# A change to a kernel

A Trainium2 kernel in Tile for eight cores. Each change is traced through the code before it is run; then its result is given, and at the end why.

## The inputs

From the reference program:

~~~python
D_MODEL = 1024
BATCH = 1
SEQ = 1024
DEPTH = 2
N_META = 16
BLOCK = 128
WINDOW = 128
A_HEADS = 8
A_KV_HEADS = 2
A_HEAD_DIM = 64
A_WIDTH = A_HEADS * A_HEAD_DIM
B_HEADS = 8
B_NOPE_DIM = 64
B_ROPE_DIM = 32
B_V_DIM = 64
B_WIDTH = B_HEADS * B_V_DIM
Q_LORA_RANK = 256
KV_LORA_RANK = 128
MIX_WIDTH = A_WIDTH + B_WIDTH
IN_SIZES = (A_WIDTH, A_KV_HEADS * A_HEAD_DIM, A_KV_HEADS * A_HEAD_DIM, A_WIDTH,
            Q_LORA_RANK, KV_LORA_RANK, B_ROPE_DIM, B_WIDTH)
IN_WIDTH = 2 * A_WIDTH + 2 * A_KV_HEADS * A_HEAD_DIM + Q_LORA_RANK + KV_LORA_RANK + B_ROPE_DIM + B_WIDTH
N_BUCKETS = 32
MAX_DISTANCE = 128
ROPE_THETA = 10000.0
EPS = 1e-6
kernel_name = "hymba_swa_mla_hybrid_encoder"
_drawn_inputs = setup_float32
def setup_float32(seed: int = 0) -> dict:
    key = jax.random.key(0)
    ks = jax.random.split(key, 16)
    f32 = jnp.float32
    nrm = lambda k, s, sc: jax.random.normal(k, s, f32) * sc
    gain = lambda k, s: 1.0 + 0.1 * jax.random.normal(k, s, f32)
    return {
        "x": nrm(ks[0], (BATCH, SEQ, D_MODEL), 1.0),
        "meta_tokens": nrm(ks[1], (N_META, D_MODEL), 1.0),
        "rel_bias_table": nrm(ks[2], (N_BUCKETS, A_HEADS), 0.5),
        "norm_in": gain(ks[3], (DEPTH, D_MODEL)),
        "w_in": nrm(ks[4], (DEPTH, D_MODEL, IN_WIDTH), D_MODEL ** -0.5),
        "sink_a": nrm(ks[5], (DEPTH, A_HEADS), 0.5),
        "norm_q_lat": gain(ks[6], (DEPTH, Q_LORA_RANK)),
        "w_uq": nrm(ks[7], (DEPTH, Q_LORA_RANK, B_HEADS * (B_NOPE_DIM + B_ROPE_DIM)), Q_LORA_RANK ** -0.5),
        "norm_kv_lat": gain(ks[8], (DEPTH, KV_LORA_RANK)),
        "w_ukv": nrm(ks[9], (DEPTH, KV_LORA_RANK, B_HEADS * (B_NOPE_DIM + B_V_DIM)), KV_LORA_RANK ** -0.5),
        "norm_out_a": gain(ks[10], (DEPTH, A_WIDTH)),
        "norm_out_b": gain(ks[11], (DEPTH, B_WIDTH)),
        "w_out": nrm(ks[12], (DEPTH, MIX_WIDTH, D_MODEL), MIX_WIDTH ** -0.5),
        "norm_final": gain(ks[13], (D_MODEL,)),
    }
def setup_float32(seed=0):
    import zlib
    import numpy as np
    out = dict(_drawn_inputs(seed))
    spreads = {}
    factors = {'sink_a': 8.0}
    for name, (base, spread) in spreads.items():
        noise = np.random.default_rng([zlib.crc32(name.encode()), seed]).standard_normal(out[name].shape)
        drawn = base * np.exp(spread * noise) if base else spread * noise
        out[name] = __import__('jax').numpy.asarray(drawn.astype(out[name].dtype))
    for name, factor in factors.items():
        out[name] = (out[name] * factor).astype(out[name].dtype)
    return out
def setup_inputs():
    return {k: jnp.asarray(v).astype(jnp.bfloat16) for k, v in setup_float32(0).items()}
~~~

## The kernel

This version passes the check below. Parts that the changes do not touch are left out, as marked.

~~~python
import numpy as np
import ml_dtypes
import concourse.bass as bass
from concourse import mybir
BF = mybir.dt.bfloat16
F32 = mybir.dt.float32
AF = mybir.ActivationFunctionType
OP = mybir.AluOpType
AX = mybir.AxisListType
ALL = [list(range(8))]
EPS = 1e-6
CORES = ("core_a", "core_b", "hbm")
NEG = -30000.0
SEG2 = 400
SEG3 = SEG2 + 511
NVEC = SEG3 + 256
BUCKET_STARTS = [0, 1, 2, 3, 4, 5, 6, 7, 8, 12, 16, 23, 32, 46, 64, 91]
def input_shard_spec():
    return {
        "x": (None, CORES, None),
        "meta_tokens": (CORES, None),
        "w_uq": (None, None, CORES),
        "w_ukv": (None, None, CORES),
    }
def _bucket(rel):
    n = abs(rel)
    b = max(i for i, s in enumerate(BUCKET_STARTS) if n >= s)
    return b + (16 if rel > 0 else 0)
def _onehot():
    m = np.zeros((33, NVEC), np.float32)
    for x in range(SEG2):
        m[_bucket(x - SEG2), x] = 1.0
    for x in range(511):
        rel = x - 255
        if abs(rel) <= 128:
            m[_bucket(rel), SEG2 + x] = 1.0
        else:
            m[32, SEG2 + x] = 1.0
    m[32, SEG3:] = 1.0
    return m.astype(ml_dtypes.bfloat16)
def _perms():
    m = np.zeros((128, 264), np.float32)
    m[:, 0:128] = np.eye(128)
    m[:, 128:256] = np.fliplr(np.eye(128))
    for p in range(8):
        m[p, 256 + (p ^ 1)] = 1.0
    return m.astype(ml_dtypes.bfloat16)
def _rope(scale):
    half = 16
    freqs = (10000.0 ** (-np.arange(half, dtype=np.float32) / half)).astype(np.float32)
    pos = np.zeros((8, 130), np.float32)
    for r in range(8):
        pos[r, :128] = 16 + 128 * r + np.arange(128)
        pos[r, 128:] = 2 * r + np.arange(2)
    ang = pos.reshape(1, -1) * freqs[:, None]
    c, s = np.cos(ang), np.sin(ang)
    return (np.concatenate([c, c, -s, s], 0) * scale).astype(np.float32)
def kernel(tc, ins, outs):
    nc = tc.nc
    out = outs[0]
    from contextlib import ExitStack
    with ExitStack() as ctx:
        cst = ctx.enter_context(tc.sbuf_pool(name="cst", bufs=1))
        wk = ctx.enter_context(tc.sbuf_pool(name="wk", bufs=2))
        w1 = ctx.enter_context(tc.sbuf_pool(name="w1", bufs=1))
        wop = ctx.enter_context(tc.sbuf_pool(name="wop", bufs=2))
        wcp = ctx.enter_context(tc.sbuf_pool(name="wcp", bufs=4))
        sm = ctx.enter_context(tc.sbuf_pool(name="sm", bufs=4))
        psp = ctx.enter_context(tc.psum_pool(name="psp", bufs=2))
        drp = ctx.enter_context(tc.tile_pool(name="drp", bufs=1, space=bass.MemoryType.DRAM))
        ctx.enter_context(tc.manual_schedule())
        def PS(tag):
            return psp.tile([128, 512], F32, name=tag, tag=tag)
        nc.scalar.preload_act_table_set("natural_log_exp_and_others")
        def open_layer():
            b = {}
            b["G1"] = w1.tile([128, 8, 390], BF, name="G1", tag="G1")
            b["KA"] = KA0
            b["YR"] = w1.tile([128, 8, 64], BF, name="YR", tag="YR")
            b["YBm"] = w1.tile([64, 8, 2], BF, name="YBm", tag="YBm")
            cm = tc.collective(replica_groups=ALL, shared_outs=[b["G1"][:], b["KA"][64:96], KV[:, 1:9], b["YR"][:], b["YBm"][:]], sems=4)
            b["cm"] = cm
            b["cc"] = cm.__enter__()
            return b
        KV = cst.tile([128, 10, 260], BF, name="KV")
        KA0 = cst.tile([128, 8, 130], BF, name="KA0")
# ... lines 87 to 92 left out
        cid = cst.tile([128, 264], BF, name="cid")
        nc.sync.dma_start(out=cid[:], in_=ident_d[:, :])
        ident, flip, swap2 = cid[:, 0:128], cid[:, 128:256], cid[:, 256:264]
        gr = cst.tile([16, 128], BF, name="gr")
        nc.sync.dma_start(out=gr[:], in_=ins["norm_in"].rearrange("l (k p) -> (l k) p", p=128))
        x_sb = w1.tile([128, 1024], BF, name="x_sb", tag="z")
        nc.sync.dma_start(out=x_sb[:], in_=ins["x"][0])
        m_sb = w1.tile([2, 1024], BF, name="m_sb", tag="gate")
# ... lines 101 to 104 left out
        def load_a(l):
            w = ins["w_in"][l].rearrange("(k p) c -> p k c", p=128)
            wA[l] = cst.tile([128, 8, 448], BF, name=f"wA{l}")
            dmas["A", l] = [eng.dma_start(out=wA[l][:, 0:4, 0:416], in_=w[:, 0:4, 1280:1696]),
                            eng.dma_start(out=wA[l][:, 4:8, 0:416], in_=w[:, 4:8, 1280:1696])]
        def swap_a(l):
            nc.gpsimd.tensor_copy(wA[l][:, :, 416:432], wA[l][:, :, 400:416])
            nc.gpsimd.tensor_copy(wA[l][:, :, 432:448], wA[l][:, :, 384:400])
        def load_x(l, store, key, c0, c1, nm):
            w = ins["w_in"][l].rearrange("(k p) c -> p k c", p=128)
            store[l] = (cst.tile([128, 8, c1 - c0], BF, name=f"{nm}{l}") if key == "B" else
                        wcp.tile([128, 8, 512], BF, name=f"{nm}{l}", tag="wcde"))
            dmas[key, l] = [eng.dma_start(out=store[l][:, 0:4], in_=w[:, 0:4, c0:c1]),
                            eng.dma_start(out=store[l][:, 4:8], in_=w[:, 4:8, c0:c1])]
        def load_o(l):
            w = ins["w_out"][l].rearrange("(e p) d -> p e d", p=128)
            wO[l] = wop.tile([128, 8, 1024], BF, name=f"wO{l}", tag="wO")
            dmas["O", l] = [eng.dma_start(out=wO[l][:, 2 * i:2 * i + 2], in_=w[:, 2 * i:2 * i + 2]) for i in range(4)]
        def after(insts, other):
            for i in insts:
                tc.add_manual_dep(i.ins, other.ins.name,
                                  mybir.DependencyInfo(mybir.DependencyClass.Sync, mybir.DependencyReason.DATA),
                                  reason="keep the DMA queues clear for an exchange")
        load_a(0)
        pid_s = nc.sync.partition_id()
        ropek = cst.tile([128, 130], F32, name="ropek")
# ... lines 131 to 133 left out
        wuq_raw = cst.tile([128, 2, 2, 96], BF, name="wuq_raw")
        wukv_raw = cst.tile([128, 2, 128], BF, name="wukv_raw")
        nc.sync.dma_start(out=wukv_raw[:], in_=ins["w_ukv"].rearrange("l p c -> p l c"))
        nc.sync.dma_start(out=wuq_raw[:], in_=ins["w_uq"].rearrange("l (k p) c -> p l k c", p=128))
        ropeq = cst.tile([128, 8, 130], F32, name="ropeq")
        nc.sync.dma_start(out=ropeq[64:128], in_=ropeq_d[:, :].rearrange("p (r t) -> p r t", r=8))
        oneh = w1.tile([33, NVEC], BF, name="oneh", tag="ez")
        nc.sync.dma_start(out=oneh[:], in_=oneh_d[:, :])
        load_x(0, wC, "C", 0, 512, "wC")
        gr2 = cst.tile([22, 128], BF, name="gr2")
        for nm, r0, r1 in (("norm_q_lat", 0, 4), ("norm_kv_lat", 4, 6), ("norm_out_a", 6, 14), ("norm_out_b", 14, 22)):
            nc.gpsimd.dma_start(out=gr2[r0:r1, :], in_=ins[nm].rearrange("l (k p) -> (l k) p", p=128))
        tab = cst.tile([33, 8], BF, name="tab")
        nc.vector.memset(tab[32:33, :], NEG)
        nc.gpsimd.dma_start(out=tab[0:32, :], in_=ins["rel_bias_table"][:, :])
        snk_b = cst.tile([128, 2, 8], BF, name="snk_b")
        snkm_b = cst.tile([8, 2, 2], BF, name="snkm_b")
# ... lines 151 to 157 left out
        ones = cst.tile([128, 128], BF, name="ones")
        twos = cst.tile([128, 128], BF, name="twos")
        nc.vector.memset(ones[:], 1.0)
        warm = w1.tile([128, 512], BF, name="warm", tag="P")
        nc.vector.memset(warm[:], 0.5)
        nc.vector.memset(KA0[96:97], 1.0)
        def warm_up(n):
            for _ in range(n):
                ps = PS("pv")
                nc.tensor.matmul(ps[:, :], lhsT=ones[:], rhs=warm[:], start=True, stop=True)
        warm_up(8)
        nc.vector.memset(twos[:], 2.0)
        gin_t = cst.tile([128, 16], F32, name="gin_t")
        gps = PS("pa")
        nc.tensor.matmul(gps[:, 0:16], lhsT=gr[:], rhs=ident[0:16, 0:16], start=True, stop=True)
        nc.vector.tensor_copy(gin_t[:], gps[:, 0:16])
        gin = gin_t[:, :].rearrange("p (l k) -> p l k", l=2)
        h0 = cst.tile([128, 8, 130], F32, name="h0")
        u0 = wk.tile([128, 8, 130], BF, name="u", tag="u")
        sq0 = w1.tile([128, 8, 130], BF, name="sq", tag="sq")
        for gi, g0 in enumerate((0, 3, 6)):
            n = min(3, 8 - g0)
            ps = PS("nat" if gi < 2 else "ps")
            for k in range(g0, g0 + n):
                o = (k - g0) * 130
                nc.tensor.matmul(ps[:, o:o + 128], lhsT=x_sb[:, k * 128:(k + 1) * 128], rhs=ident, start=True, stop=True)
            for k in range(g0, g0 + n):
                o = (k - g0) * 130
                nc.tensor.matmul(ps[:, o + 128:o + 130], lhsT=m_sb[0:2, k * 128:(k + 1) * 128], rhs=ident[0:2, 0:2],
                                 start=True, stop=True)
            p3 = ps[:, 0:n * 130].rearrange("p (a t) -> p a t", t=130)
            nc.scalar.copy(h0[:, g0:g0 + n, :], p3)
            nc.vector.tensor_tensor(u0[:, g0:g0 + n, :], h0[:, g0:g0 + n, :], gin[:, 0, g0:g0 + n].unsqueeze(2).broadcast_to([128, n, 130]), op=OP.mult)
        for g0 in (0, 4):
            nc.scalar.activation(sq0[:, g0:g0 + 4, :], h0[:, g0:g0 + 4, :], AF.Square)
        nc.gpsimd.memset(KV[:, 0, :], 0.0)
        nc.gpsimd.memset(KV[:, 9, :], 0.0)
        KMt = cst.tile([128, 128], BF, name="KMt")
        nc.gpsimd.memset(KMt[:], 0.0)
        nc.gpsimd.memset(KMt[96:97, 0:16], 1.0)
        QM = cst.tile([128, 2, 2, 4], BF, name="QM")
        nc.gpsimd.memset(QM[:], 0.0)
        VA = cst.tile([128, 9, 128], BF, name="VA")
        kpad = [[cst.tile([128, 402], BF, name=f"kpad{kv}{par}") for par in range(2)] for kv in range(2)]
# ... lines 202 to 209 left out
        gall = cst.tile([128, 22], F32, name="gall")
        gam = cst.tile([128, 2, 8], BF, name="gam")
        def small_weights():
            g2 = PS("pv")
            nc.tensor.matmul(g2[:, 0:22], lhsT=gr2[:], rhs=ident[0:22, 0:22], start=True, stop=True)
            nc.scalar.copy(gall[:], g2[:, 0:22])
            gq_ = gall[:, 0:4].rearrange("p (l k) -> p l k", l=2)
            for l in range(2):
                wuq[l] = cst.tile([128, 2, 128], BF, name=f"wuq{l}")
                wukv[l] = cst.tile([128, 128], BF, name=f"wukv{l}")
# ... lines 220 to 230 left out
        bias = cst.tile([128, 8, 402], BF, name="bias")
        biasm = cst.tile([8, 2, 146], BF, name="biasm")
        def bias_vec():
            vec_d = drp.tile([8, NVEC], BF, name="vec_d")
            vec = w1.tile([8, NVEC], BF, name="vec", tag="P")
            for i, c0 in enumerate(range(0, NVEC, 512)):
                c1 = min(NVEC, c0 + 512)
                ps = PS("pv")
                nc.tensor.matmul(ps[0:8, 0:c1 - c0], lhsT=tab[:], rhs=oneh[:, c0:c1], start=True, stop=True)
                nc.scalar.copy(vec[:, c0:c1], ps[0:8, 0:c1 - c0])
            return vec_d, vec
        def bias_tables(vec_d, vec):
            d = [nc.sync.dma_start(out=vec_d[:], in_=vec[:])]
            vt = vec_d[:, :].tensor
            def toep(off, np_, width):
                return bass.AP(vt, off, [[1, np_], [NVEC, 8], [1, width]])
            off_prev = (pid_s == 0) * (SEG3 - SEG2) + SEG2
            off_next = (pid_s == 7) * (SEG3 - SEG2 - 256) + (SEG2 + 256)
# ... lines 249 to 253 left out
            for par in range(2):
                for i2 in range(2):
                    off = (SEG2 + 254 + (i2 * 2 + par) * NVEC) - pid_s * 2
                    nc.sync.dma_start(out=biasm[par * 4 + i2 * 2:par * 4 + i2 * 2 + 2, :, 0:144],
                                      in_=bass.AP(vt, off, [[1, 2], [4 * NVEC, 2], [1, 144]]))
            return d
        def rsq(out_ap, in_ap, scale, tmp, eps=EPS):
            nc.scalar.activation(tmp, in_ap, AF.Ln, bias=eps, scale=scale)
            nc.scalar.activation(out_ap, tmp, AF.Exp, scale=-0.5)
        def layer(l, u, sq, last, b, more_pool):
            T = 128 if last else 130
# ... lines 265 to 271 left out
            csq = wk.tile([128, 3, 130], BF, name="csq", tag="csq")
# ... lines 273 to 276 left out
            r = wk.tile([128, 130], F32, name="r", tag="r")
            tmp = wk.tile([128, 130], F32, name="tmp", tag="tmp")
            rsq(r[:], psM[:, 0:130], 1.0 / 1024, tmp[:])
            ee = wk.tile([128, 130], F32, name="ee", tag="ee")
# ... lines 281 to 288 left out
            csr = wk.tile([128, 130], F32, name="csr", tag="csr")
            v = w1.tile([128, 2, 130], F32, name="v", tag="v")
            f = w1.tile([128, 2, 130], F32, name="f", tag="f")
            krt = wk.tile([128, 130], F32, name="krt", tag="krt")
            kr = wk.tile([128, 130], BF, name="kr", tag="kr")
            r8 = wk.tile([128, 130], F32, name="r8", tag="r8")
# ... lines 295 to 300 left out
            mine = w1.tile([128, 3, 130], BF, name="mine", tag="mine")
# ... lines 302 to 315 left out
            mine2 = w1.tile([128, 2, 130], BF, name="mine2", tag="mine2")
# ... lines 317 to 322 left out
            QA = w1.tile([128, 4, 130], BF, name="QA", tag="QA")
# ... lines 324 to 336 left out
            z = w1.tile([128, 8, T], BF, name="z", tag="z")
            ez = w1.tile([128, 8, T], F32, name="ez", tag="ez")
            gate = w1.tile([128, 8, T], BF, name="gate", tag="gate")
            def gates(part):
                w0 = part * 4
                wt = wE[l] if part else wD[l]
                for g0, n in ((w0, 3), (w0 + 3, 1)):
                    ps = PS("pa")
                    for j in range(n):
                        c = (g0 + j) % 4 * 128
                        for k in range(8):
                            nc.tensor.matmul(ps[:, j * T:(j + 1) * T], lhsT=wt[:, k, c:c + 128], rhs=u[:, k, 0:T],
                                             start=(k == 0), stop=(k == 7))
                        if j < n - 1:
                            yield
                    lag.append(lambda ps=ps, g0=g0, n=n: nc.vector.tensor_tensor(
                        z[:, g0:g0 + n, :], ps[:, 0:n * T].rearrange("p (a t) -> p a t", t=T),
                        r[:, 0:T].unsqueeze(1).broadcast_to([128, n, T]), op=OP.mult))
                    yield
                c = slice(w0, w0 + 4)
                lag.append(lambda: nc.vector.tensor_scalar_max(ez[:, c], z[:, c], -80.0))
                yield
                nc.scalar.activation(ez[:, c], ez[:, c], AF.Exp, scale=-1.0)
                yield
                nc.scalar.activation(ez[:, c], ez[:, c], AF.Ln, bias=1.0)
                yield
                nc.scalar.activation(gate[:, c], ez[:, c], AF.Exp, scale=-1.0)
                e = nc.vector if part else nc.gpsimd
                e.tensor_tensor(gate[:, c], gate[:, c], z[:, c], op=OP.mult)
                e.tensor_tensor(gate[:, c], gate[:, c], gam[:, l, c].unsqueeze(2).broadcast_to([128, 4, T]), op=OP.mult)
                yield
            gm = w1.tile([128, 16], BF, name="gm", tag="gm")
            nc.gpsimd.tensor_copy(gm[:].rearrange("p (a t) -> p a t", t=2), G1[:, :, 388:390])
            QB = w1.tile([128, 8, 130], BF, name="QB", tag="QB")
            grp = ((0, 3), (3, 6), (6, 8))
            def prep_k(i):
                s0, s1_ = grp[i]
                n = s1_ - s0
                ps = PS("nat")
                nc.tensor.matmul(ps[:, 0:n * 130], lhsT=wukv[l][:], rhs=G1[:, s0:s1_, 260:390], start=True, stop=True)
                nc.scalar.copy(KA[0:64, s0:s1_, :], ps[0:64, 0:n * 130].rearrange("p (a t) -> p a t", t=130))
            def prep_q(i):
                s0, s1_ = grp[i]
                n = s1_ - s0
                ps = PS("ps")
                for k in range(2):
                    nc.tensor.matmul(ps[:, 0:n * 130], lhsT=wuq[l][:, k, :], rhs=G1[:, s0:s1_, k * 130:(k + 1) * 130],
                                     start=(k == 0), stop=(k == 1))
                p3 = ps[:, 0:n * 130].rearrange("p (a t) -> p a t", t=130)
                nc.scalar.activation(QB[0:64, s0:s1_, :], p3[0:64], AF.Copy, scale=96.0 ** -0.5)
                tq = wk.tile([128, 3, 130], F32, name="tq", tag="tq")
                nc.vector.tensor_tensor(tq[64:128, 0:n], p3[64:128], ropeq[64:128, s0:s1_, :], op=OP.mult)
                nc.vector.tensor_tensor(QB[64:96, s0:s1_, :], tq[64:96, 0:n], tq[96:128, 0:n], op=OP.add)
            def prep_v():
                ps = PS("pa")
                for s in range(8):
                    nc.tensor.matmul(ps[:, s * 64:(s + 1) * 64], lhsT=G1[:, s, 260:388], rhs=wukv[l][:, 64:128], start=True, stop=True)
                nc.scalar.copy(VA[:, 0:8, 0:64], ps[:, 0:512].rearrange("p (a t) -> p a t", t=64))
                ps = PS("pa")
                nc.tensor.matmul(ps[0:16, 0:64], lhsT=gm[:], rhs=wukv[l][:, 64:128], start=True, stop=True)
                nc.scalar.copy(VA[0:16, 8, 0:64], ps[0:16, 0:64])
            mxa = w1.tile([128, 9, 3], F32, name="mxa", tag="mxa")
            nms = {}
            lag = []
            def N(c, i):
                t, hf = 2 * c + i // 2, i % 2
                ps = PS("nat")
                nc.tensor.matmul(ps[:, :], lhsT=QB[0:96, t, 0:128], rhs=KA[0:96, 4 * hf:4 * hf + 4, 0:128], start=True, stop=True)
                nc.vector.reduce_max(mxa[:, t, hf:hf + 1], ps[:, :], axis=AX.X)
                if i == 3 and c > 0:
                    row_max(c)
            def N_meta(t0, t1):
                ps = PS("pa")
                for t in range(t0, t1):
                    nc.tensor.matmul(ps[:, t * 16:(t + 1) * 16], lhsT=QB[0:96, t, 0:128], rhs=KMt[0:96, 0:16], start=True, stop=True)
                nc.vector.reduce_max(mxa[:, t0:t1, 2], ps[:, t0 * 16:t1 * 16].rearrange("p (a t) -> p a t", t=16), axis=AX.X)
            def row_max(c):
                nms[c] = sm.tile([128, 2], BF, name="nm", tag="nm")
                nc.vector.tensor_reduce(nms[c][:], mxa[:, 2 * c:2 * c + 2, :], axis=AX.X, op=OP.max, negate=True)
            def R(c):
                ps = PS("ps")
                for i in range(2):
                    nc.tensor.matmul(ps[:, i * 128:(i + 1) * 128], lhsT=nms[c][:, i:i + 1].broadcast_to([128, 128]), rhs=ident,
                                     start=True, stop=True)
                nc.scalar.copy(QB[96:97, 2 * c:2 * c + 2, 0:128], ps[96:97, 0:256].rearrange("p (a t) -> p a t", t=128))
            prep_k(0)
            prep_q(0)
            prep_k(1)
            prep_k(2)
            nc.gpsimd.tensor_copy(KMt[0:96, 0:16].rearrange("p (a t) -> p a t", t=2), KA[0:96, :, 128:130])
            N(0, 0)
            N(0, 1)
            prep_q(1)
            N(0, 2)
            N(0, 3)
            prep_q(2)
            N_meta(0, 2)
            row_max(0)
            prep_v()
            R(0)
            N(1, 0)
            N(1, 1)
            N_meta(2, 8)
            qm = w1.tile([128, 16], BF, name="qm", tag="qm")
            if not last:
                nc.gpsimd.tensor_copy(qm[0:96].rearrange("p (a t) -> p a t", t=2), QB[0:96, :, 128:130])
            cc.wait_inc(s2, inc2, acquire=[KV[:, 1:9]])
            for kv in range(2):
                src = slice(kv * 64, kv * 64 + 64)
                for par in range(2):
                    dst = slice(par * 64, par * 64 + 64)
                    kp = kpad[kv][par]
# ... lines 449 to 451 left out
            vband = w1.tile([128, 400], BF, name="vband", tag="vband")
            nc.gpsimd.tensor_copy(vband[:, 16:400].rearrange("p (a t) -> p a t", t=128), KV[:, bass.ds(pid_g, 3), 130:258])
            nc.gpsimd.tensor_copy(vband[:, 0:16].rearrange("p (a t) -> p a t", t=2), KV[:, 1:9, 258:260])
            if not last:
                km = [w1.tile([128, 146], BF, name=f"km{kv}", tag=f"km{kv}") for kv in range(2)]
                vm = w1.tile([128, 144], BF, name="vm", tag="vm")
# ... lines 458 to 468 left out
                nc.gpsimd.tensor_copy(biasm[:, :, 144:145], snkm_b[:, l, :].unsqueeze(2))
            else:
                more_pool()
            YN = w1.tile([128, 8, 64], BF, name="YN", tag="YN")
            YTm = w1.tile([64, 8, 2], BF, name="YTm", tag="YTm")
            PTs, pvs = {}, {}
            def S(c, p):
                if p == 0:
                    PTs[c] = wk.tile([128, 9, 256], BF, name="PT", tag="PT")
                ps = PS("ps")
                js = range(2 * p, min(9, 2 * p + 2))
                for i, j in enumerate(js):
                    kk = KA[0:97, j, 0:128] if j < 8 else KMt[0:97, :]
                    nc.tensor.matmul(ps[:, i * 256:(i + 1) * 256], lhsT=kk, rhs=QB[0:97, 2 * c:2 * c + 2, 0:128], start=True, stop=True)
                n = len(js)
                nc.scalar.activation(PTs[c][:, js[0]:js[0] + n, :], ps[:, 0:n * 256].rearrange("p (a t) -> p a t", t=256), AF.Exp)
            def V(c, p):
                if p == 0:
                    pvs[c] = PS("pv")
                for n in range((0, 4, 8, 12, 15)[p], (4, 8, 12, 15, 18)[p]):
                    i, j = n // 9, n % 9
                    nc.tensor.matmul(pvs[c][:, i * 65:i * 65 + 65], lhsT=PTs[c][:, j, i * 128:(i + 1) * 128], rhs=VA[:, j, 0:65],
                                     start=(j == 0), stop=(j == 8))
            def F(c):
                p3 = pvs[c][:, 0:130].rearrange("p (a t) -> p a t", t=65)
                rc = wk.tile([128, 2], F32, name="rc", tag="rc")
                nc.vector.reciprocal(rc[:], p3[:, :, 64])
                return nc.vector.tensor_tensor(YN[:, 2 * c:2 * c + 2, :], p3[:, :, 0:64], rc[:].unsqueeze(2).broadcast_to([128, 2, 64]),
                                               op=OP.mult)
            def b_meta():
                for i in range(3):
                    ps = PS("pa")
                    n = 512 if i < 2 else 16
                    kk = KA[0:96, 4 * i:4 * i + 4, 0:128] if i < 2 else KMt[0:96, 0:16]
                    nc.tensor.matmul(ps[0:16, 0:n], lhsT=qm[0:96], rhs=kk, start=True, stop=True)
                    nc.vector.reduce_max(mxa[0:16, 8, i:i + 1], ps[0:16, 0:n], axis=AX.X)
                    yield
                nm = sm.tile([128, 2], BF, name="nm", tag="nm")
                nc.vector.tensor_reduce(nm[0:16, 0:1], mxa[0:16, 8, :], axis=AX.X, op=OP.max, negate=True)
                ps = PS("pa")
                nc.tensor.matmul(ps[:, 0:16], lhsT=nm[0:16, 0:1].broadcast_to([16, 128]), rhs=ident[0:16, 0:16], start=True, stop=True)
                lag.append(lambda ps=ps: nc.scalar.copy(qm[96:97], ps[96:97, 0:16]))
                yield
                yield
                PTq = w1.tile([128, 9, 16], BF, name="PTq", tag="PTq")
                ps = PS("pa")
                for j in range(9):
                    kk = KA[0:97, j, 0:128] if j < 8 else KMt[0:97, :]
                    nc.tensor.matmul(ps[:, j * 16:(j + 1) * 16], lhsT=kk, rhs=qm[0:97], start=True, stop=True)
                lag.append(lambda ps=ps: nc.scalar.activation(PTq[:], ps[:, 0:144].rearrange("p (a t) -> p a t", t=16), AF.Exp))
                yield
                yield
                po = PS("pa")
                for j in range(9):
                    nc.tensor.matmul(po[:, 0:16], lhsT=VA[:, j, :], rhs=PTq[:, j, :], start=(j == 0), stop=(j == 8))
                def fin_():
                    rq = sm.tile([64, 16], F32, name="rq", tag="rq")
                    nc.scalar.activation(rq[:], po[64:128, 0:16], AF.Ln)
                    nc.scalar.activation(rq[:], rq[:], AF.Exp, scale=-1.0)
                    nc.vector.tensor_tensor(YTm[:], po[0:64, 0:16].rearrange("p (a t) -> p a t", t=2),
                                            rq[:].rearrange("p (a t) -> p a t", t=2), op=OP.mult)
                lag.append(fin_)
                yield
            YA = w1.tile([128, 4, 130], BF, name="YA", tag="YA")
            P = w1.tile([128, 8, 402], BF, name="P", tag="P")
            nmx = w1.tile([128, 8], F32, name="nmx", tag="nmx")
            den = w1.tile([128, 8], F32, name="den", tag="den")
            rden = w1.tile([128, 8], F32, name="rden", tag="rden")
            V2 = w1.tile([100, 4, 2, 2, 64], BF, name="V2", tag="V2")
            PTAs, dgs = {}, {}
            def a_vals():
                ps = PS("pa")
                for i in range(4):
                    nc.tensor.matmul(ps[0:100, i * 128:(i + 1) * 128], lhsT=vband[:, i * 100:(i + 1) * 100], rhs=ident, start=True, stop=True)
                def c_():
                    nc.scalar.copy(V2[:, :, :, 0, :], ps[0:100, :].rearrange("p (a b c) -> p a b c", a=4, b=2))
                    nc.gpsimd.tensor_copy(V2[:, :, :, 1, :], V2[:, :, :, 0, :])
                lag.append(c_)
            def a_logits(h):
                kv = h // 4
                ps = PS("pa")
                nc.tensor.matmul(ps[:, 0:401], lhsT=QA[:, h // 2, 0:128], rhs=kpad[kv][h % 2][:, 0:401], start=True, stop=False)
                nc.tensor.matmul(ps[:, 0:401], lhsT=flip, rhs=bias[:, h, 0:401], start=False, stop=True)
                nc.vector.tensor_reduce(nmx[:, h:h + 1], ps[:, 0:401], axis=AX.X, op=OP.max, negate=True)
                lag.append(lambda: nc.scalar.activation(P[:, h, 0:401], ps[:, 0:401], AF.Exp, bias=nmx[:, h:h + 1],
                                                        accum_out=den[:, h:h + 1]))
            def a_den(kv):
                hs = slice(kv * 4, kv * 4 + 4)
                nc.vector.reciprocal(rden[:, hs], den[:, hs])
                dgs[kv] = wk.tile([128, 4, 128], BF, name="dg", tag="dg")
                nc.gpsimd.tensor_tensor(dgs[kv][:], ident.unsqueeze(1).broadcast_to([128, 4, 128]),
                                        rden[:, hs].unsqueeze(2).broadcast_to([128, 4, 128]), op=OP.mult)
                PTAs[kv] = wk.tile([100, 4, 4, 128], BF, name="PTA", tag="PTA")
            def a_trans(h):
                kv, hh = h // 4, h % 4
                ps = PS("pa")
                for i in range(4):
                    nc.tensor.matmul(ps[0:100, i * 128:(i + 1) * 128], lhsT=P[:, h, i * 100:(i + 1) * 100], rhs=dgs[kv][:, hh, :],
                                     start=True, stop=True)
                eng_copy = nc.scalar.copy if hh % 2 else nc.vector.tensor_copy
                lag.append(lambda: eng_copy(PTAs[kv][:, :, hh, :], ps[0:100, :].rearrange("p (a t) -> p a t", t=128)))
            def a_pv(kv):
                po = PS("pa")
                for i in range(4):
                    nc.tensor.matmul(po[:, :], lhsT=V2[:, i, kv].rearrange("p a b -> p (a b)"), rhs=PTAs[kv][:, i].rearrange("p a t -> p (a t)"),
                                     start=(i == 0), stop=(i == 3))
                po4 = po[:, :].rearrange("p (i e t) -> p i e t", i=2, e=2)
                def c_():
                    for par in range(2):
                        pr = slice(par * 64, par * 64 + 64)
                        nc.vector.tensor_copy(YA[pr, kv * 2:kv * 2 + 2, 0:128], po4[pr, :, par, :])
                lag.append(c_)
            def a_meta():
                VM = w1.tile([72, 2, 2, 2, 64], BF, name="VM", tag="VM")
                ps = PS("pa")
                for i in range(2):
                    nc.tensor.matmul(ps[0:72, i * 128:(i + 1) * 128], lhsT=vm[:, i * 72:(i + 1) * 72], rhs=ident, start=True, stop=True)
                def c1(ps=ps):
                    nc.scalar.copy(VM[:, :, :, 0, :], ps[0:72, 0:256].rearrange("p (a b c) -> p a b c", a=2, b=2))
                    nc.gpsimd.tensor_copy(VM[:, :, :, 1, :], VM[:, :, :, 0, :])
                lag.append(c1)
                yield
                ps = PS("pa")
                for kv in range(2):
                    o = slice(kv * 146, kv * 146 + 145)
                    nc.tensor.matmul(ps[0:8, o], lhsT=QM[:, kv].rearrange("p a b -> p (a b)"), rhs=km[kv][:, 0:145], start=True, stop=False)
                    nc.tensor.matmul(ps[0:8, o], lhsT=swap2[0:8, :], rhs=biasm[:, kv, 0:145], start=False, stop=True)
                nmm = sm.tile([8, 2], F32, name="nmm", tag="nmm")
                dm = sm.tile([8, 2], F32, name="dm", tag="dm")
                nc.vector.tensor_reduce(nmm[:], ps[0:8, 0:292].rearrange("p (a t) -> p a t", t=146)[:, :, 0:145], axis=AX.X, op=OP.max, negate=True)
                Pm = wk.tile([8, 2, 146], BF, name="Pm", tag="Pm")
                def c2(ps=ps):
                    for kv in range(2):
                        nc.scalar.activation(Pm[:, kv, 0:145], ps[0:8, kv * 146:kv * 146 + 145], AF.Exp, bias=nmm[:, kv:kv + 1],
                                             accum_out=dm[:, kv:kv + 1])
                lag.append(c2)
                yield
                yield
                dgm = wk.tile([8, 2, 8], BF, name="dgm", tag="dgm")
                PTm = wk.tile([72, 2, 2, 8], BF, name="PTm", tag="PTm")
                nc.vector.reciprocal(dm[:], dm[:])
                for kv in range(2):
                    nc.vector.tensor_scalar_mul(dgm[:, kv, :], ident[0:8, 0:8], dm[:, kv:kv + 1])
                yield
                ps = PS("pa")
                for kv in range(2):
                    for i in range(2):
                        o = (kv * 2 + i) * 8
                        nc.tensor.matmul(ps[0:72, o:o + 8], lhsT=Pm[:, kv, i * 72:(i + 1) * 72], rhs=dgm[:, kv, :], start=True, stop=True)
                lag.append(lambda ps=ps: nc.vector.tensor_copy(PTm[:], ps[0:72, 0:32].rearrange("p (a b c) -> p a b c", a=2, b=2)))
                yield
                yield
                po = PS("pa")
                for kv in range(2):
                    for i in range(2):
                        nc.tensor.matmul(po[:, kv * 8:kv * 8 + 8], lhsT=VM[:, i, kv].rearrange("p a b -> p (a b)"), rhs=PTm[:, kv, i, :],
                                         start=(i == 0), stop=(i == 1))
                def c3():
                    for kv in range(2):
                        for par in range(2):
                            pr = slice(par * 64, par * 64 + 64)
                            nc.vector.tensor_copy(YA[pr, kv * 2:kv * 2 + 2, 128:130],
                                                  po[pr, kv * 8 + par * 4:kv * 8 + par * 4 + 4].rearrange("p (a t) -> p a t", t=2))
                lag.append(c3)
                yield
            def window():
                for op, h in ((a_vals, None), (a_logits, 0), (a_logits, 1), (a_logits, 2), (a_logits, 3), (a_logits, 4), (a_logits, 5),
                              (a_den, 0), (a_logits, 6), (a_trans, 0), (a_logits, 7), (a_trans, 1), (a_trans, 2), (a_den, 1), (a_trans, 3),
                              (a_trans, 4), (a_pv, 0), (a_trans, 5), (a_trans, 6), (a_trans, 7), (None, None), (a_pv, 1)):
                    if op is None:
                        yield
                    elif h is None:
                        op()
                        yield
                    else:
                        op(h)
                        if op is not a_den:
                            yield
            def both(a, b, wait=0):
                live = [a, b]
                n = 0
                while live:
                    for g in list(live):
                        if g is b and n < wait:
                            continue
                        if next(g, "end") == "end":
                            live.remove(g)
                    n += 1
                    yield
            def then(*gs):
                for g in gs:
                    yield from g
            fill = then(window() if last else both(window(), then(b_meta(), a_meta())), gates(0), gates(1))
            def flush():
                todo = lag[:]
                lag.clear()
                for fn in todo:
                    fn()
            def step(n=1):
                for _ in range(n):
                    flush()
                    end = next(fill, "end")
                return end
            N(1, 2)
            N(1, 3)
            for c in range(5):
                for p in range(5):
                    if c < 4:
                        S(c, p)
                    if c > 0:
                        V(c - 1, p)
                    if c + 2 < 4 and p < 4:
                        N(c + 2, p)
                    if p == 2 and c + 1 < 4:
                        R(c + 1)
                    if 0 < c < 4:
                        step(2 if p % 2 else 1)
                    elif c == 0 and p > 1:
                        step()
                if 0 < c < 4:
                    lag.append(lambda c=c: F(c - 1))
            flush()
            fin = F(3)
            if not last:
                inc4 = cc.remote_dma_broadcast_einops(YBm[:], YTm[:], remote_sem=s4, rearrange="R p S t -> S p R t")
            inc3 = cc.remote_dma_broadcast_einops(YR[:], YN[:], remote_sem=s3, rearrange="R p S f -> S p R f")
            if l == 0:
# ... lines 696 to 698 left out
                load_x(1, wD, "D", 768, 1280, "wD")
                load_x(1, wE, "E", 1696, 2208, "wE")
                after(dmas["C", 1], fin)
            else:
                load_o(1)
                after(dmas["O", 1], sent)
            while step() != "end":
                pass
            flush()
            if not last:
                cc.wait_inc(s4, inc4, acquire=[YBm[:]])
            cc.wait_inc(s3, inc3, acquire=[YR[:]])
            b["cm"].__exit__(None, None, None)
            YG = w1.tile([128, 8, T], BF, name="YG", tag="YG")
            ysq = w1.tile([128, 8, T], BF, name="ysq", tag="ysq")
            ry = w1.tile([128, 2, T], F32, name="ry", tag="ry")
            tmy = w1.tile([128, 2, T], F32, name="tmy", tag="tmy")
            def out_norm(Y, sq_, g, out_, ry_, tmy_, n):
                nc.vector.tensor_tensor(sq_, Y, Y, op=OP.mult)
                nc.vector.tensor_tensor(out_, Y, g, op=OP.mult)
                ps = PS("pa")
                for i in range(4):
                    nc.tensor.matmul(ps[:, 0:n], lhsT=ones[:], rhs=sq_[:, i, :], start=(i == 0), stop=(i == 3))
                rsq(ry_, ps[:, 0:n], 1.0 / 512, tmy_)
                nc.vector.tensor_tensor(out_, out_, ry_.unsqueeze(1).broadcast_to([128, 4, n]), op=OP.mult)
            out_norm(YA[:, :, 0:T], ysq[:, 0:4, :], gate[:, 0:4, :], YG[:, 0:4, :], ry[:, 0, :], tmy[:, 0, :], T)
            def norm_b():
                ssq = sm.tile([128, 1], F32, name="ssq", tag="ssq")
                nc.scalar.activation(ysq[:, 4:8, 0:128], YR[:].rearrange("p (a e) f -> p a (e f)", e=2), AF.Square, accum_out=ssq[:])
                rsq(ssq[:], ssq[:], 1.0 / 512, ssq[:])
                dgb = wk.tile([128, 128], BF, name="dgb", tag="dgb")
                nc.vector.tensor_scalar_mul(dgb[:], ident, ssq[:])
                ps = PS("pa")
                for i in range(4):
                    nc.tensor.matmul(ps[:, i * 128:(i + 1) * 128], lhsT=YR[:, 2 * i:2 * i + 2, :].rearrange("p a f -> p (a f)"), rhs=dgb[:],
                                     start=True, stop=True)
                nc.vector.tensor_tensor(YG[:, 4:8, 0:128], ps[:, :].rearrange("p (a t) -> p a t", t=128), gate[:, 4:8, 0:128], op=OP.mult)
            if not last:
                YBx = w1.tile([128, 4, 2], BF, name="YBx", tag="YBx")
                for par in range(2):
                    nc.gpsimd.tensor_copy(YBx[par * 64:par * 64 + 64], YBm[:].rearrange("p (a e) t -> p a e t", e=2)[:, :, par, :])
                out_norm(YBx[:], ysq[:, 4:8, 128:130], gate[:, 4:8, 128:130], YG[:, 4:8, 128:130], ry[:, 1, 128:130], tmy[:, 1, 128:130], 2)
            return YG, norm_b
        YG, norm_b = layer(0, u0, sq0, False, bufs0, None)
        h1 = cst.tile([128, 8, 130], F32, name="h1")
        u1 = wk.tile([128, 8, 130], BF, name="u", tag="u")
        sq1 = w1.tile([128, 8, 130], BF, name="sq", tag="sq")
        swap_a(1)
        pso = [PS(t) for t in ("nat", "nat", "ps", "ps", "pv", "pv", "pa")]
        for mt in range(7):
            for e in range(4):
                nc.tensor.matmul(pso[mt][:, 0:130], lhsT=wO[0][:, e, mt * 128:(mt + 1) * 128], rhs=YG[:, e, :], start=(e == 0), stop=False)
        norm_b()
        pso.append(PS("pa"))
        for mt in range(8):
            for e in (range(4, 8) if mt < 7 else range(8)):
                nc.tensor.matmul(pso[mt][:, 0:130], lhsT=wO[0][:, e, mt * 128:(mt + 1) * 128], rhs=YG[:, e, :],
                                 start=(mt == 7 and e == 0), stop=(e == 7))
            nc.vector.tensor_tensor(h1[:, mt, :], pso[mt][:, 0:130], h0[:, mt, :], op=OP.add)
            nc.scalar.activation(u1[:, mt, :], h1[:, mt, :], AF.Copy, scale=gin[:, 1, mt:mt + 1])
            nc.scalar.activation(sq1[:, mt, :], h1[:, mt, :], AF.Square)
        bufs1 = open_layer()
        late = {}
        def more_pool():
            late["hb"] = w1.tile([128, 8, 128], BF, name="hb", tag="G1")
            nc.gpsimd.tensor_copy(late["hb"][:], h1[:, :, 0:128])
        YG, norm_b = layer(1, u1, sq1, True, bufs1, more_pool)
        hb = late["hb"]
        gfin = w1.tile([128, 1024], BF, name="gfin", tag="ez")
        gf = ins["norm_final"][:]
        nc.sync.dma_start(out=gfin[:], in_=bass.AP(gf.tensor, gf.offset, [[0, 128], [1, 1024]]))
        pf = [PS("nat"), PS("nat")]
        sq2 = cst.tile([128, 2], F32, name="sq2")
        junk = w1.tile([128, 512], BF, name="junk", tag="VM")
# ... lines 773 to 785 left out
        rf = cst.tile([128, 1], F32, name="rf")
        nc.vector.tensor_tensor(rf[:], sq2[:, 0:1], sq2[:, 1:2], op=OP.add)
        rsq(rf[:], rf[:], 1.0 / 1024, rf[:])
        of = w1.tile([128, 1024], BF, name="of", tag="QB")
# ... lines 790 to 792 left out
        FO = wop.tile([128, 8, 1024], BF, name="FO", tag="wO")
# ... lines 794 to 801 left out
~~~

## The check

Each version is built for the chip and then run in the instruction-level simulator with its race detector on. The run must end, and the outputs must be finite and agree with the reference within bounds. A version can fail by a data race, a semaphore race, a deadlock, NaN or inf, wrong values, a read of memory that it has not written, or a refusal by the build. The simulator fills memory that was never written with NaN and refuses most reads of bytes that still belong to an earlier tile. Tile gives a tile its slot at its first write; tiles of one tag take their slots in the order in which the code first writes them, while other ready work may be reordered; a deadlock over slots is found when the kernel is built.

## Change 1, to the kernel above

~~~diff
--- before.py
+++ after.py
@@ -70,7 +70,7 @@
         drp = ctx.enter_context(tc.tile_pool(name="drp", bufs=1, space=bass.MemoryType.DRAM))
         ctx.enter_context(tc.manual_schedule())
         def PS(tag):
-            return psp.tile([128, 512], F32, name=tag, tag=tag)
+            return psp.tile([128, 512], F32, name=tag, tag=tag, bufs={"pa": 3, "pv": 1}.get(tag, 2))
         nc.scalar.preload_act_table_set("natural_log_exp_and_others")
         def open_layer():
             b = {}
@@ -188,6 +188,7 @@
             p3 = ps[:, 0:n * 130].rearrange("p (a t) -> p a t", t=130)
             nc.scalar.copy(h0[:, g0:g0 + n, :], p3)
             nc.vector.tensor_tensor(u0[:, g0:g0 + n, :], h0[:, g0:g0 + n, :], gin[:, 0, g0:g0 + n].unsqueeze(2).broadcast_to([128, n, 130]), op=OP.mult)
+        warm_up(7)
         for g0 in (0, 4):
             nc.scalar.activation(sq0[:, g0:g0 + 4, :], h0[:, g0:g0 + 4, :], AF.Square)
         nc.gpsimd.memset(KV[:, 0, :], 0.0)
@@ -403,7 +404,7 @@
                 ps = PS("nat")
                 nc.tensor.matmul(ps[:, :], lhsT=QB[0:96, t, 0:128], rhs=KA[0:96, 4 * hf:4 * hf + 4, 0:128], start=True, stop=True)
                 nc.vector.reduce_max(mxa[:, t, hf:hf + 1], ps[:, :], axis=AX.X)
-                if i == 3 and c > 0:
+                if i == 3 and c > 1:
                     row_max(c)
             def N_meta(t0, t1):
                 ps = PS("pa")
@@ -418,28 +419,20 @@
                 for i in range(2):
                     nc.tensor.matmul(ps[:, i * 128:(i + 1) * 128], lhsT=nms[c][:, i:i + 1].broadcast_to([128, 128]), rhs=ident,
                                      start=True, stop=True)
-                nc.scalar.copy(QB[96:97, 2 * c:2 * c + 2, 0:128], ps[96:97, 0:256].rearrange("p (a t) -> p a t", t=128))
+                return lambda: nc.scalar.copy(QB[96:97, 2 * c:2 * c + 2, 0:128], ps[96:97, 0:256].rearrange("p (a t) -> p a t", t=128))
             prep_k(0)
             prep_q(0)
             prep_k(1)
             prep_k(2)
             nc.gpsimd.tensor_copy(KMt[0:96, 0:16].rearrange("p (a t) -> p a t", t=2), KA[0:96, :, 128:130])
-            N(0, 0)
-            N(0, 1)
-            prep_q(1)
-            N(0, 2)
-            N(0, 3)
-            prep_q(2)
+            for i in range(4):
+                N(0, i)
             N_meta(0, 2)
             row_max(0)
+            prep_q(1)
+            R(0)()
             prep_v()
-            R(0)
-            N(1, 0)
-            N(1, 1)
-            N_meta(2, 8)
             qm = w1.tile([128, 16], BF, name="qm", tag="qm")
-            if not last:
-                nc.gpsimd.tensor_copy(qm[0:96].rearrange("p (a t) -> p a t", t=2), QB[0:96, :, 128:130])
             cc.wait_inc(s2, inc2, acquire=[KV[:, 1:9]])
             for kv in range(2):
                 src = slice(kv * 64, kv * 64 + 64)
@@ -505,10 +498,10 @@
                     yield
                 nm = sm.tile([128, 2], BF, name="nm", tag="nm")
                 nc.vector.tensor_reduce(nm[0:16, 0:1], mxa[0:16, 8, :], axis=AX.X, op=OP.max, negate=True)
+                yield
                 ps = PS("pa")
                 nc.tensor.matmul(ps[:, 0:16], lhsT=nm[0:16, 0:1].broadcast_to([16, 128]), rhs=ident[0:16, 0:16], start=True, stop=True)
                 lag.append(lambda ps=ps: nc.scalar.copy(qm[96:97], ps[96:97, 0:16]))
-                yield
                 yield
                 PTq = w1.tile([128, 9, 16], BF, name="PTq", tag="PTq")
                 ps = PS("pa")
@@ -516,7 +509,6 @@
                     kk = KA[0:97, j, 0:128] if j < 8 else KMt[0:97, :]
                     nc.tensor.matmul(ps[:, j * 16:(j + 1) * 16], lhsT=kk, rhs=qm[0:97], start=True, stop=True)
                 lag.append(lambda ps=ps: nc.scalar.activation(PTq[:], ps[:, 0:144].rearrange("p (a t) -> p a t", t=16), AF.Exp))
-                yield
                 yield
                 po = PS("pa")
                 for j in range(9):
@@ -632,8 +624,8 @@
                 lag.append(c3)
                 yield
             def window():
-                for op, h in ((a_vals, None), (a_logits, 0), (a_logits, 1), (a_logits, 2), (a_logits, 3), (a_logits, 4), (a_logits, 5),
-                              (a_den, 0), (a_logits, 6), (a_trans, 0), (a_logits, 7), (a_trans, 1), (a_trans, 2), (a_den, 1), (a_trans, 3),
+                for op, h in ((a_vals, None), (a_logits, 0), (a_logits, 1), (a_logits, 2), (a_logits, 3), (a_logits, 4), (a_den, 0),
+                              (a_logits, 5), (a_logits, 6), (a_logits, 7), (a_trans, 0), (a_trans, 1), (a_den, 1), (a_trans, 2), (a_trans, 3),
                               (a_trans, 4), (a_pv, 0), (a_trans, 5), (a_trans, 6), (a_trans, 7), (None, None), (a_pv, 1)):
                     if op is None:
                         yield
@@ -644,49 +636,58 @@
                         op(h)
                         if op is not a_den:
                             yield
-            def both(a, b, wait=0):
-                live = [a, b]
-                n = 0
-                while live:
-                    for g in list(live):
-                        if g is b and n < wait:
-                            continue
-                        if next(g, "end") == "end":
-                            live.remove(g)
-                    n += 1
-                    yield
             def then(*gs):
                 for g in gs:
                     yield from g
-            fill = then(window() if last else both(window(), then(b_meta(), a_meta())), gates(0), gates(1))
+            fill = then(window(), gates(0), gates(1))
+            metas = iter(()) if last else then(b_meta(), a_meta())
             def flush():
                 todo = lag[:]
                 lag.clear()
                 for fn in todo:
                     fn()
             def step(n=1):
+                flush()
                 for _ in range(n):
-                    flush()
                     end = next(fill, "end")
-                return end
-            N(1, 2)
-            N(1, 3)
+                m = next(metas, "end")
+                return end == "end" and m == "end"
+            row = None
             for c in range(5):
                 for p in range(5):
                     if c < 4:
                         S(c, p)
                     if c > 0:
                         V(c - 1, p)
-                    if c + 2 < 4 and p < 4:
-                        N(c + 2, p)
-                    if p == 2 and c + 1 < 4:
-                        R(c + 1)
+                    if c == 0:
+                        if p == 1 or p == 2:
+                            N(1, 2 * p - 2)
+                            N(1, 2 * p - 1)
+                        if p == 2:
+                            prep_q(2)
+                            if not last:
+                                nc.gpsimd.tensor_copy(qm[0:96].rearrange("p (a t) -> p a t", t=2), QB[0:96, :, 128:130])
+                        if p == 3:
+                            N_meta(2, 8)
+                            row_max(1)
+                        if p > 2:
+                            N(2, 2 * p - 6)
+                            N(2, 2 * p - 5)
+                        if p == 4:
+                            lag.append(R(1))
+                    elif c == 1 and p < 4:
+                        N(3, p)
+                    if 0 < c < 3 and p == 2:
+                        row = R(c + 1)
                     if 0 < c < 4:
                         step(2 if p % 2 else 1)
                     elif c == 0 and p > 1:
                         step()
+                    if row:
+                        lag.append(row)
+                        row = None
                 if 0 < c < 4:
-                    lag.append(lambda c=c: F(c - 1))
+                    F(c - 1)
             flush()
             fin = F(3)
             if not last:
@@ -702,7 +703,7 @@
             else:
                 load_o(1)
                 after(dmas["O", 1], sent)
-            while step() != "end":
+            while not step():
                 pass
             flush()
             if not last:
@@ -744,7 +745,7 @@
         u1 = wk.tile([128, 8, 130], BF, name="u", tag="u")
         sq1 = w1.tile([128, 8, 130], BF, name="sq", tag="sq")
         swap_a(1)
-        pso = [PS(t) for t in ("nat", "nat", "ps", "ps", "pv", "pv", "pa")]
+        pso = [PS(t) for t in ("nat", "nat", "ps", "ps", "pv", "pa", "pa")]
         for mt in range(7):
             for e in range(4):
                 nc.tensor.matmul(pso[mt][:, 0:130], lhsT=wO[0][:, e, mt * 128:(mt + 1) * 128], rhs=YG[:, e, :], start=(e == 0), stop=False)
~~~

### Trace

1. Hunks in order.
 - `PS` passes `bufs`: pa 3, pv 1, nat 2, ps 2.
 - `warm_up(7)` is added after the u0 loop (tag pv, reads `warm`).
 - `N` calls `row_max` only for c > 1.
 - `R` returns its copy as a lambda.
 - The prologue drops `prep_q(2)`, the N(1,·) calls, `N_meta(2, 8)` and the `qm` copy, and runs `prep_v` after `R(0)()`.
 - `b_meta` moves one yield and loses another.
 - The `window` list is reordered.
 - `both` goes; `metas` becomes a second generator. `step` flushes once per call, not once per advance.
 - The c/p loop places the removed work, and F runs directly.
 - The tail loop tests `step()`, and `pso` takes one pv and two pa.

2. Bank count: 3 + 1 + 2 + 2 = 8 banks, each tile [128,512] F32 = 2 KiB. The Trainium skill's PSUM page gives 8 banks of 2 KiB per partition, so the pool fits exactly.

3. Does one pv slot suffice? V(c-1) runs in trip c, and `F(c - 1)` is issued at the end of trip c. The next `pvs[c] = PS("pv")` is written at trip c+1, p=0. For c=1: V(0,0..4), F(0), then V(1,0) at c=2. At c=4, V(3) follows F(2), and F(3) follows the loop. The old lagged F would have come after V(c,0); the direct call removes that. `warm_up`, `g2` and `bias_vec` each use one pv tile at a time. Uses in left-out lines are not visible.

4. `warm_up(7)`: `warm` (tag "P") is memset earlier, and `vec`, the next tile of that tag, is defined later. Its matmuls are start=True into pv, which nobody reads. Closed.

5. Are QB columns written before use? prep_q(0) gives t 0–2, prep_q(1) 3–5, prep_q(2) 6–7. N(0,·) uses t 0,1. At c=0 p=1, N(1,0..1) uses t=2; at p=2, N(1,2..3) uses t=3; prep_q(1) came earlier. `N_meta(2, 8)` at p=3 follows prep_q(2) at p=2. N(2,·) at p=3,4 uses t 4,5. N(3,p) at c=1 uses t 6,7. The `qm` copy at p=2 follows prep_q(2) and precedes the first `step()`, so `b_meta` reads written bytes.

6. Row maxima: row_max(0) follows N(0,·) and N_meta(0,2). row_max(1) at p=3 follows N(1,3) and N_meta(2,8), so all three mxa columns exist. N(2,3) at p=4 calls row_max(2); N(3,3) at c=1 p=3 calls row_max(3).
 Row 96 of QB: R(0)() precedes S(0). R(1) is appended at c=0 p=4 and flushed by the `step()` of that same trip, before S(1,0). R(2) is appended after the step at c=1 p=2 and flushed at p=3. R(3) likewise at c=2, reading nms[3] from c=1. Tag nm: nms0, nms1, nms2, b_meta's nm, then nms3 over nms0, already used by R(0).

7. ps slots with a lagged R copy: at c=1, S(1,2), R(2), S(1,3). S(1,3) takes the slot of S(1,2), whose exp is already issued; the R(2) copy flushes next, before S(1,4). Two slots hold.

8. Does one flush per `step(2)` leave a reader ahead of its lagged writer? Advances: 1 a_vals, 2–6 L0–L4, 7 den0+L5, 8 L6, 9 L7, 10 T0, 11 T1, 12 den1+T2, 13 T3, 14 T4, 15 pv0, 16 T5, 17 T6, 18 T7, 19 none, 20 pv1, 21–24 gates(0).
 Calls: c=0 gives 1, 2, 3. c=1 gives 4 | 5,6 | 7 | 8,9 | 10. c=2 gives 11 | 12,13 | 14 | 15,16 | 17. c=3 gives 18 | 19,20 | 21 | 22,23 | 24.
 den0 in call 7 needs L3 (advance 5), flushed as that call starts. den1 in 12 needs L7 (advance 9), flushed at call 10. pv0 in 15 needs T3 (advance 13), flushed at call 14. pv1 in 20 needs T7 (advance 18), flushed at the start of call 19,20. In gates the lagged max is advance 25 and the Exp is 26; both fall in the one-advance tail, with a flush between.

9. Metas, one per step. m1–m3 are the maxima, m4 `nm`, m5 the matmul with the lagged qm[96]. m6 reads qm[0:97] after the next flush. m7 reads PTq after its flush. m8 lags VM. m9 makes the logits and lags the exp writing `dm`. m10 flushes that exp, and m11 takes the reciprocal. m12 lags PTm and m14 reads it; c3 is flushed at c=3 p=1. YTm is written at m8's flush, before its broadcast.

10. pa slots: a step holds at most two fill tiles plus one meta tile, for instance L3, L4 and m5 at c=1 p=1. The next step flushes all readers first, so three suffice. N_meta at c=0 p=3 meets one lagged tile, a_vals. For pso, two pa stay open, norm_b's tile is the third, and pso[7] is first written after mt=5, 6 are consumed.

11. Does moving prep_q(2) meet another tile in G1's slot? In layer 1 `more_pool()` still runs before the S loop and writes `hb` with `tag="G1"`, one buffer, while prep_q(2) now reads `G1[:, 6:8, ...]` at c=0 p=2. So the hb copy on gpsimd must wait for a PE read that comes later in the code.

12. Is that wait circular? Before prep_q(2), PE runs S(0,0..2) and N(1,·), needing only QB, KA, KMt, scalar exps and vector maxima. The gpsimd work behind hb starts with V2 and dg, needed only after prep_q(2). vband and the KMt copy precede hb. No engine cycle exists, and the release orders write after read.
 Can a first write precede, in code order, the last read of its slot's old tile? wcde has 4 slots, and layer 1's C, D and E join layer 0's. In the passing version `load_x(1, wE, ...)` comes before gates(0)'s last matmuls and all of gates(1). If layer 0's D and E are loaded through `load_x`, as C is (those calls are not printed), that DMA already waited for a later read. With other ready work free to proceed, hb waits and then runs.

13. The tail: `step()` is true when fill and metas have both ended; `iter(())` ends at once in layer 1. fill outlasts metas in layer 0, and the last gate work is issued before the true result.

14. Weighing: every lagged value is flushed before its reader, and the slots fit. The riskiest new access is hb over G1 with prep_q(2) outstanding. It resolves as a one-way wait, `ps` and QB needing no gpsimd work behind it; a builder that walks strictly in code order would instead report a deadlock. Unseen uses of pv are a smaller risk. The forecast is a pass, with deadlock as the main alternative.

Verdict before the run: it passes the check (chance of passing: 70 in 100).

### Result

The version passed the check.

## Why change 1 passed

A near version deadlocked:

~~~text
concourse.bass_interp.DeadlockException: Deadlock detected!
Tile YR_1239 (needed by I-1241, InstRemoteDMABroadcastHostgenTriggerAnt from kernel.py::83) is waiting for a slot of tag 'YR' (without tag= or offset=, a tile's tag is its name) of pool 'w1' (bufs=1); all of that tag's slots are held by YR_123.
Tile pv_1135 (needed by I-1157, InstMatmult from kernel.py::751) is waiting for a slot of tag 'pv' (without tag= or offset=, a tile's tag is its name) of pool 'psp' (bufs=1); all of that tag's slots are held by pv_1134.
If the tiles on a line above must be live at the same time, raise bufs= for their tag or give some of them another tag.
[cut]
~~~

From that version to this one:

~~~diff
--- before.py
+++ after.py
@@ -746,5 +746,5 @@
         sq1 = w1.tile([128, 8, 130], BF, name="sq", tag="sq")
         swap_a(1)
-        pso = [PS(t) for t in ("nat", "nat", "ps", "ps", "pv", "pv", "pa")]
+        pso = [PS(t) for t in ("nat", "nat", "ps", "ps", "pv", "pa", "pa")]
         for mt in range(7):
             for e in range(4):
~~~

The place most easily broken is the accumulators in `pso`. Seven are opened, and each gets its first half with `stop=False`. They stay live until `norm_b()` has run and the second loop issues `stop=(e == 7)` and the add into `h1`. So all seven need slots at once.

`bufs={"pa": 3, "pv": 1}.get(tag, 2)` gives pv one slot. The line that keeps this right is `pso = [PS(t) for t in ("nat", "nat", "ps", "ps", "pv", "pa", "pa")]`: two nat, two ps, one pv, two pa. The third pa slot serves `norm_b`'s tile. `pso[7]`, also pa, is first written at mt=7, after that tile's reader and the adds of mt=5 and 6 are issued.

The near version differs only in naming pv twice. Its message has pv_1135, needed by matmul I-1157, waiting on pv_1134. The holder is freed only by mt=4's add, after second-half matmuls that stand behind mt=5's first half on the tensor queue. The `YR` line is likely a consequence: layer 0's `YR` is read by `norm_b`, whose matmuls are behind the same stop.

The rule, tiles live together need as many slots, comes from the message. In the kernel before the change pv had two slots, which protected the pair.

On a chip. No chip run of this version is shown, and a pass in the simulator leaves that open.

The trace in hindsight. The forecast was right. Step 10 came closest to the deciding place: it counts pa in `pso`, two open plus `norm_b`'s as third, but not pv. Step 3 asks whether one pv slot suffices and goes through V, F, `warm_up`, `g2` and `bias_vec` without `pso`; only step 1 notes that it "takes one pv and two pa". The near version broke exactly there. The advance and call counts of steps 8 and 9 recount correctly.

The pass settles the doubt of steps 11, 12 and 14: `hb` over `G1`, with `prep_q(2)` still to read, is a wait that resolves, and no deadlock is reported. Step 12's weight-slot argument rested on left-out load calls, and step 3 left unseen pv uses open.

To carry over. When a change lowers `bufs` for a PSUM tag, count every place that holds several tiles of that tag at once, including accumulators opened in one loop and closed in a later one, and confirm that each set fits the new count.
